# A change to a kernel

A Trainium2 kernel in raw Bass. Each change is traced through the code before it is run; then its result is given, and at the end why.

## The inputs

From the reference program:

~~~python
D_MODEL = 1024
BATCH = 1
SEQ = 256
DEPTH = 2
GRID_W = 64
CTX_LEN = 256
CHUNK = 128
Q_BLOCK = 128
RET_HEADS = 4
RET_DK = 32
RET_DV = 64
GLA_HEADS = 4
GLA_DK = 32
GLA_DV = 64
GLA_LOWRANK = 16
GLA_TAU = 16.0
DIFF_HEADS = 4
DIFF_DH = 64
ROPE_BASE = 10000.0
D_MIX = RET_HEADS * RET_DV + GLA_HEADS * GLA_DV + 2 * DIFF_HEADS * DIFF_DH
IN_WIDTHS = (RET_HEADS * RET_DK, RET_HEADS * RET_DK, RET_HEADS * RET_DV, RET_HEADS * RET_DV,
             GLA_HEADS * GLA_DK, GLA_HEADS * GLA_DK, GLA_HEADS * GLA_DV, GLA_HEADS * GLA_DV, GLA_LOWRANK,
             2 * DIFF_HEADS * DIFF_DH, 2 * DIFF_HEADS * DIFF_DH, 2 * DIFF_HEADS * DIFF_DH)
N_IN = 3088
N_EXPERTS = 64
TOP_K = 6
N_GROUPS = 8
TOPK_GROUPS = 4
D_EXPERT = 256
D_SHARED = 256
ROUTED_SCALE = 2.5
MOE_BLOCK = 128
EPS = 1e-6
kernel_name = 'hybrid_ret_gla_diffattn_moe_dit_block'
_drawn_inputs = setup_inputs
def setup_inputs(seed: int = 0) -> dict:
    key = jax.random.key(seed)
    ks = jax.random.split(key, 32)
    f32 = jnp.float32
    L, D = DEPTH, D_MODEL
    nrm = lambda k, shape, s: jax.random.normal(k, shape, f32) * s
    gamma = 1.0 - 2.0 ** (-5.0 - jnp.arange(RET_HEADS, dtype=f32))
    ret_logit0 = jnp.log(gamma) - jnp.log1p(-gamma)
    return {
        'x': nrm(ks[0], (BATCH, SEQ, D), 1.0),
        'c': nrm(ks[1], (BATCH, D), 1.0),
        'ctx': nrm(ks[2], (BATCH, CTX_LEN, D), 1.0),
        'c_ctx': nrm(ks[3], (D,), 1.0),
        'w_mod': nrm(ks[4], (L, D, 6 * D), 0.5 * D ** -0.5),
        'b_mod': nrm(ks[5], (L, 6 * D), 0.01),
        'g_pre_mix': 1.0 + nrm(ks[6], (L, D), 0.05),
        'g_post_mix': 1.0 + nrm(ks[7], (L, D), 0.05),
        'g_pre_ffn': 1.0 + nrm(ks[8], (L, D), 0.05),
        'g_post_ffn': 1.0 + nrm(ks[9], (L, D), 0.05),
        'w_in': nrm(ks[10], (L, D, N_IN), D ** -0.5),
        'w_out': nrm(ks[11], (L, D_MIX, D), D_MIX ** -0.5),
        'ret_decay_logit': ret_logit0[None, None, :] + nrm(ks[12], (L, 2, RET_HEADS), 0.1),
        'gla_w_gate': nrm(ks[13], (L, 2, GLA_LOWRANK, GLA_HEADS * GLA_DK), GLA_LOWRANK ** -0.5),
        'gla_b_gate': nrm(ks[14], (L, 2, GLA_HEADS * GLA_DK), 0.1),
        'gla_norm_g': 1.0 + nrm(ks[15], (L, GLA_DV), 0.05),
        'diff_lambda': nrm(ks[16], (L, 4, DIFF_DH), 0.1),
        'diff_norm_g': 1.0 + nrm(ks[17], (L, 2 * DIFF_DH), 0.05),
        'w_router': nrm(ks[18], (L, D, N_EXPERTS), D ** -0.5),
        'router_bias': nrm(ks[19], (L, N_EXPERTS), 0.01),
        'w_exp_gate': nrm(ks[20], (L, N_EXPERTS, D, D_EXPERT), D ** -0.5),
        'w_exp_up': nrm(ks[21], (L, N_EXPERTS, D, D_EXPERT), D ** -0.5),
        'w_exp_down': nrm(ks[22], (L, N_EXPERTS, D_EXPERT, D), D_EXPERT ** -0.5),
        'w_sh_gate': nrm(ks[23], (L, D, D_SHARED), D ** -0.5),
        'w_sh_up': nrm(ks[24], (L, D, D_SHARED), D ** -0.5),
        'w_sh_down': nrm(ks[25], (L, D_SHARED, D), D_SHARED ** -0.5),
    }
def setup_inputs(seed=0):
    import zlib
    import numpy as np
    out = dict(_drawn_inputs(seed))
    spreads = {}
    factors = {}
    for name, (base, spread) in spreads.items():
        noise = np.random.default_rng([zlib.crc32(name.encode()), seed]).standard_normal(out[name].shape)
        drawn = base * np.exp(spread * noise) if base else spread * noise
        out[name] = __import__('jax').numpy.asarray(drawn.astype(out[name].dtype))
    for name, factor in factors.items():
        out[name] = (out[name] * factor).astype(out[name].dtype)
    return out
~~~

## The kernel

This version passes the check below. Parts that the changes do not touch are left out, as marked.

~~~python
import math
from contextlib import ExitStack
import numpy as np
import concourse.bass as bass
from concourse import mybir
D = 1024
P = 128
KO = D // P
DEPTH = 2
SEQ = 256
CTX = 256
TOK = SEQ + CTX
TILES = TOK // P
GRID_W = 64
N_IN = 3088
NE = 64
TOPK = 6
# ... lines 18 to 21 left out
SLOTS = 64
SLOTW = 3 * KO * DE
NSLOT = 4
# ... lines 25 to 27 left out
GLA_SCALE = 32 ** -0.5
DIFF_SCALE = 64 ** -0.5
TAU = 16.0
# ... lines 31 to 36 stand in the diff
    n = tokens * TOPK // SLOTS
    return (n + NSLOT - 1) // NSLOT * NSLOT
def shape_constants():
# ... lines 40 to 43 left out
    def rope(dh):
        quarter, half = dh // 4, dh // 2
        dd = i % dh
        which, w = dd // half, dd % half
# ... lines 48 to 52 left out
        first = w < quarter
# ... lines 54 to 80 left out
    c["zero"] = np.zeros((P, 96), f)
    q = np.arange(SEQ)[None, None, :]
    k = (np.arange(2)[None, :, None] * P + i[:, None, None])
# ... lines 84 to 90 stand in the diff
for _k, _v in CONSTS.items():
    COFF[_k] = (_at, _v.shape[1])
    _at += _v.shape[1]
CWIDTH = _at
def hybrid_block(nc, x, c, ctx, c_ctx, w_mod, b_mod, g_pre_mix, g_post_mix, g_pre_ffn, g_post_ffn,
# ... lines 96 to 98 left out
    f32, u32, i32 = mybir.dt.float32, mybir.dt.uint32, mybir.dt.int32
    ALU, ACT, AX = mybir.AluOpType, mybir.ActivationFunctionType, mybir.AxisListType
    stack = ExitStack()
    sems = {}
    def sem(name):
        if name not in sems:
            sems[name] = stack.enter_context(nc.semaphore(name))
# ... lines 106 to 111 stand in the diff
        wreg = sb("wreg", 2 * SLOTW)
        qkreg = sb("qkreg", SLOTW)
        vreg = sb("vreg", SLOTW)
        areg = sb("areg", SLOTW)
        tmp = sb("tmp", 4096)
# ... lines 117 to 125 left out
        lamt = sb("lamt", DEPTH * 8)
# ... lines 127 to 129 left out
        mskt = sb("mskt", len(LEVELS) * P, mybir.dt.uint8)
        retc = sb("retc", DEPTH * 5 * 4)
        st = sb("st", 512)
# ... lines 133 to 142 stand in the diff
        ngt = sb("ngt", 1, i32, parts=1)
        eps = sb("eps", 1)
        bank = [stack.enter_context(nc.psum_tensor(f"bank{i}", [P, 512], f32)) for i in range(8)]
        def const(name, parts=P):
# ... lines 147 to 154 stand in the diff
        mixT = areg[:, 0:TILES * D].rearrange("p (k t) -> p k t", k=KO)
        slot = [wreg[:, 0:SLOTW], wreg[:, SLOTW:2 * SLOTW], qkreg[:, :], vreg[:, :]]
        qk = qkreg[:, :].rearrange("p (n t) -> p n t", t=TOK)
# ... lines 158 to 177 left out
        full = [sem(f"bank{i}_full") for i in range(8)]
        free = [sem(f"bank{i}_free") for i in range(8)]
        uses, where, turn = [0] * 8, {}, {"g": 0, "l": 0}
        pools = {"g": (0, 1, 2, 3, 4, 5), "l": (6, 7)}
        def bank_of(pe, key, pool="g"):
# ... lines 183 to 189 left out
        def done(ins, key):
            ins.then_inc(full[where[key][0]], 1)
        def product(eng, key):
            b, n = where[key]
            eng.wait_ge(full[b], n + 1)
            return bank[b]
        def release(ins, key):
            ins.then_inc(free[where[key][0]], 1)
        def taken(eng, key):
            b, n = where[key]
            eng.wait_ge(free[b], n + 1)
        def ge(eng, s, v):
            if not (isinstance(v, int) and v <= 0):
                eng.wait_ge(s, v)
        class Chain:
            def __init__(self, eng, name):
                self.eng, self.s, self.n = eng, sem(name), 0
            def __call__(self, ins):
                self.n += 1
                ins.then_inc(self.s, 1)
                self.eng.wait_ge(self.s, self.n)
            def mark(self, ins):
                self.n += 1
                ins.then_inc(self.s, 1)
            def wait(self):
                if self.n:
                    self.eng.wait_ge(self.s, self.n)
        BOOT_LOADS = 28
        def boot(eng):
            eng.wait_ge(sem("boot_loaded"), 16 * BOOT_LOADS)
        def last_use(l, i):
# ... lines 221 to 233 stand in the diff
            else:
                eng.wait_ge(sem(f"x_done{l - 1}"), t + 1)
        @block.tensor
        def _(pe):
            mm, tr = nc.tensor.matmul, nc.tensor.transpose
            boot(pe)
            pe.wait_ge(sem("cond_done"), 1)
            for l in range(DEPTH):
# ... lines 242 to 244 left out
                def loaded(i, n=1):
                    loads[i % 2] += 16 * n
                    pe.wait_ge(sem(f"w{l}_{i % 2}_loaded"), loads[i % 2])
# ... lines 248 to 250 left out
                for k in range(KO):
                    w = loaded(k).rearrange("p (j n k) -> p j n k", j=6, k=KO)
                    for j in range(6):
                        for o in range(KO):
                            at = (j * KO + o) * 2
# ... lines 256 to 457 left out
                def broadcast(j, s, key):
                    for half in range(2):
                        b = bank_of(pe, key + (half,))
                        for i in range(4):
                            last = mm(b[:, i * P:(i + 1) * P], mcol[:, j, half * 4 + i, s:s + 1].to_broadcast([P, P]),
                                      ident, start=True, stop=True)
# ... lines 464 to 509 left out
                done(last, ("rank", l))
                b = bank_of(pe, ("cnt", l))
                for t in range(nt):
# ... lines 513 to 519 stand in the diff
                done(mm(b[:, 0:NE], xcol.to_broadcast([NE, P]), const("exc_b", NE)[:, 0:NE], start=True, stop=True), ("xs", l))
                b = bank_of(pe, ("xe", l))
                done(mm(b[0:NE, 0:1], const("inc_f", NE)[:, 0:NE], xcol, start=True, stop=True), ("xe", l))
# ... lines 523 to 528 left out
                pe.wait_ge(sem(f"shared_h{l}"), 2)
                for t in range(nt):
                    for half in range(2):
                        b = bank_of(pe, ("sd", l, t, half))
                        for m in range(2):
                            last = mm(b[:, :], areg[:, 4096 + m * 512 + t * P:4096 + m * 512 + (t + 1) * P],
# ... lines 535 to 601 stand in the diff
        def _(sp):
            n = [0]
            def load(dst, src):
                n[0] += 1
                sp.dma_start(dst, src).then_inc(sem("boot_loaded"), 16)
# ... lines 607 to 626 left out
            for l in range(DEPTH):
# ... lines 628 to 642 left out
                for k in range(KO):
                    slot_free(k)
                    sp.dma_start(slot[k % 2], w_mod[l].rearrange("(p k) n -> p k n", k=KO)[:, k, :])\
                        .then_inc(sem(f"w{l}_{k % 2}_loaded"), 16)
                for i, (col, width) in enumerate(IN_LOADS):
                    slot_free(KO + i)
                    s = (KO + i) % 2
                    sp.dma_start(slot[s][:, 0:KO * width].rearrange("p (k n) -> p k n", k=KO),
                                 w_in[l].rearrange("(p k) n -> p k n", k=KO)[:, :, col:col + width])\
                        .then_inc(sem(f"w{l}_{s}_loaded"), 16)
                for half in range(2):
                    slot_free(13 + half)
                    s = (13 + half) % 2
                    sp.dma_start(slot[s][:, 0:4096].rearrange("p (k n) -> p k n", k=KO),
                                 w_out[l].rearrange("(p k) n -> p k n", k=KO)[:, :, half * 512:(half + 1) * 512])\
                        .then_inc(sem(f"w{l}_{s}_loaded"), 16)
                slot_free(15)
                for dst, src in ((slot[1][:, 0:2048], w_sh_gate[l].rearrange("(p k) n -> p (k n)", k=KO)),
                                 (slot[1][:, 2048:4096], w_sh_up[l].rearrange("(p k) n -> p (k n)", k=KO)),
                                 (slot[1][:, 4096:6144], w_sh_down[l].rearrange("(p m) n -> p (m n)", m=2))):
                    sp.dma_start(dst, src).then_inc(sem(f"w{l}_1_loaded"), 16)
                def expert(e, j):
# ... lines 665 to 671 stand in the diff
                sp.wait_ge(sem(f"h2_{l}"), nt)
                expert(2, 2)
# ... lines 674 to 677 left out
                with sp.Fori(1, HAND) as g:
                    for j in range(NSLOT):
                        sp.wait_ge(sem(f"down{l}"), (g - 1) * NSLOT + j + 1)
                        expert(g * NSLOT + j, j)
                sp.wait_ge(sem(f"routed{l}"), 1)
                ng = sp.value_load(ngt[0:1, 0:1], min_val=0, max_val=extra_blocks(nt * P) // NSLOT) + NE // NSLOT
                with sp.Fori(HAND, ng) as g:
                    for j in range(NSLOT):
                        e = sp.value_load(tab[0:1, bass.ds(g * NSLOT + j, 1)], min_val=0, max_val=NE - 1)
# ... lines 687 to 695 stand in the diff
            sp.wait_ge(sem("stored"), 32)
        @block.scalar
        def _(act):
            A = nc.scalar.activation
# ... lines 700 to 706 left out
            A(lamt[:, 4:8], lamt[:, 0:4], ACT.Exp).then_inc(sem("boot_exps"), 1)
            act.wait_ge(sem("boot_ready"), 1)
            for l in range(DEPTH):
                nt = nt_of(l)
                ntok = nt * P
                nx = extra_blocks(ntok)
                def copy(out_, in_, key, scale=1.0, func=ACT.Copy):
                    release(A(out_, in_, func, scale=scale), key)
                def root_mean_square(src, junk, s, name):
                    chain(A(junk, src, ACT.Square, accum_out=st[:, s:s + 1]))
                    A(st[:, s + 1:s + 2], st[:, s:s + 1], ACT.Sqrt, scale=1.0 / D, bias=eps[:, 0:1])\
                        .then_inc(sem(name), 1)
# ... lines 719 to 726 left out
                for t in range(TILES):
                    s = 0 if t < 2 else 1
                    for half in range(2):
                        key = ("t1", l, t, half)
                        b = product(act, key)
                        for i in range(4):
                            k = half * 4 + i
                            last = A(hT[:, k, t * P:(t + 1) * P], b[:, i * P:(i + 1) * P], ACT.Identity,
                                     scale=mcol[:, SC1, k, s:s + 1], bias=mcol[:, SH1, k, s:s + 1])
# ... lines 736 to 856 left out
                copy(rsc[:, 0:nt * NE], product(act, ("rt", l))[:, 0:nt * NE], ("rt", l), func=ACT.Sigmoid)
                for m in range(2):
# ... lines 859 to 902 stand in the diff
            TT, TS, STT = V.tensor_tensor, V.tensor_scalar, V.scalar_tensor_tensor
            link = Chain(dve, "dve_chain")
# ... lines 905 to 911 stand in the diff
            TS(small[:, 16:32], retl[:, :], 0.0, None, ALU.min)
            lp = tmp[:, 0:512].rearrange("p (n two a) -> p n two a", two=2, a=64)
            prod4 = tmp[:, 512:768].rearrange("p (n a) -> p n a", a=64)
            link(TT(prod4, lp[:, :, 0, :], lp[:, :, 1, :], ALU.mult))
            total(lamt[:, 0:4], prod4).then_inc(sem("boot_sums"), 1)
# ... lines 917 to 921 left out
            for l in range(DEPTH):
                TT(lamt[:, 8 + l:9 + l], e4[:, l, 1:2], e4[:, l, 0:1], ALU.subtract)
                TS(diffg[:, l * 128:(l + 1) * 128], diffg[:, l * 128:(l + 1) * 128], 1.0 - lam_init(l), None, ALU.mult)
                link(TT(r5[:, l, 0:2, :], zmin[:, l], lnz[:, l], ALU.subtract))
                TS(lamt[:, 8 + l:9 + l], lamt[:, 8 + l:9 + l], -lam_init(l), None, ALU.add)
# ... lines 927 to 939 stand in the diff
                    if t >= 2:
                        product(dve, ("t1", l, t - 2, 1))
# ... lines 942 to 956 left out
                for i, n in enumerate((RQ, RK, 4, 5, 6, 7, 8, 9, 10, 11)):
# ... lines 958 to 964 left out
                    TT(qk[:, n, 0:SEQ], qk[:, n, 0:SEQ], part, ALU.add).then_inc(sem(f"roped{l}"), 1)
                for t in range(TILES):
                    key = ("z", l, t)
                    dve.wait_ge(sem(f"lnz{l}"), t + 1)
# ... lines 969 to 974 stand in the diff
                    release(STT(attd[:, h, 0:nt, :], b[:, 0:ntok].rearrange("p (t a) -> p t a", t=nt), 2.0,
                                ident.unsqueeze(1).to_broadcast([P, nt, P]), ALU.mult, ALU.mult), key)
# ... lines 977 to 1022 left out
                for h in range(4):
# ... lines 1024 to 1033 left out
                    for kt in range(TILES):
                        key = ("rs", l, h, kt)
                        b = product(dve, key)
                        if kt < 2:
                            ins = TT(ratt(h, kt), b[:, 0:SEQ], D4[:, kt, 1, :], ALU.mult)
                        else:
                            at = 1024 + (kt - 2) * 512
                            ins = TT(ratt(h, kt)[:, 0:ntok], b[:, 0:ntok], tmp[:, at:at + ntok], ALU.mult)
# ... lines 1042 to 1107 left out
                row = const("row")
# ... lines 1109 to 1146 left out
                n6 = nt * TOPK
# ... lines 1148 to 1155 left out
                w6, rk, xs, q6, lo = (small[:, 512 + 24 * i:512 + 24 * i + n6] for i in range(5))
# ... lines 1157 to 1161 left out
                for m in range(2):
                    taken(dve, ("sh", l, m, 0))
                    key = ("sh", l, m, 1)
                    b = product(dve, key)
                    ins = TT(areg[:, 4096 + m * 512:4096 + m * 512 + ntok], areg[:, 5120 + m * 512:5120 + m * 512 + ntok],
                             b[:, 0:ntok], ALU.mult)
                    release(ins, key)
                    taken(dve, key)
                    V.tensor_copy(lamt[:, 14:15], lamt[:, 8:9]).then_inc(sem(f"shared_h{l}"), 1)
                b = product(dve, ("rank", l))
                release(TT(PR4, OH, per(b[:, 0:nt * NE], NE).unsqueeze(2).to_broadcast(full4), ALU.mult), ("rank", l))
                taken(dve, ("rank", l))
                link(total(rk, PR3))
                b = product(dve, ("cnt", l))
                release(V.tensor_copy(small[0:NE, 1:2], b[0:NE, 0:1]), ("cnt", l))
# ... lines 1177 to 1187 left out
                TS(small[0:NE, 128:128 + nx], row[0:NE, 0:nx], small[0:NE, 2:3], None, ALU.is_ge).then_inc(sem(f"ended{l}"), 1)
                b = product(dve, ("nx", l))
                release(V.tensor_copy(small[0:1, 3:4], b[0:1, 0:1]), ("nx", l))
# ... lines 1191 to 1202 left out
                    link(STT(q6, rk, float(SLOTS * j), q6, ALU.is_ge, ALU.add))
                STT(lo, q6, -float(SLOTS), rk, ALU.mult, ALU.add)
                link(TT(xs, xs, q6, ALU.add))
# ... lines 1206 to 1261 stand in the diff
                for t in range(nt):
                    s = 0 if t < 2 else 1
                    dve.wait_ge(sem(f"rms4_{l}"), t + 1)
                    link(V.reciprocal(st[:, 40 + t:41 + t], st[:, 25 + 2 * t:26 + 2 * t]))
                    f = areg[:, t * D:(t + 1) * D]
                    link(STT(f, f, st[:, 40 + t:41 + t], qkreg[:, s * D:(s + 1) * D], ALU.mult, ALU.mult))
                    TT(Xt[:, t, :], Xt[:, t, :], f, ALU.add).then_inc(sem(f"x_done{l}"), 1)
        @block.gpsimd
# ... lines 1270 to 1280 stand in the diff
                for t in range(nt):
                    pool.wait_ge(sem(f"h2_{l}"), t + 1)
                    pool.dma_start(h2d[l][t * P:(t + 1) * P, :], tmp[:, (t % 2) * D:(t % 2 + 1) * D])\
                        .then_inc(sem(f"h2_stored{l}"), 16)
                    pool.wait_ge(sem(f"h2_stored{l}"), 16 * (t + 1))
                pool.wait_ge(sem(f"routed{l}"), 1)
# ... lines 1287 to 1323 stand in the diff
def kernel(**inputs):
    import concourse.bacc as bacc
# ... lines 1326 to 1336 left out
~~~

## The check

Each version is built for the chip and then run in the instruction-level simulator with its race detector on. The run must end, and the outputs must be finite and agree with the reference within bounds. A version can fail by a data race, a semaphore race, a deadlock, NaN or inf, wrong values, a read of memory that it has not written, or a refusal by the build. The simulator fills memory that was never written with NaN and refuses most reads of bytes that still belong to an earlier tile.

## Change 1, to the kernel above

~~~diff
--- before.py
+++ after.py
@@ -31,6 +31,7 @@
 ROUTED_SCALE = 2.5
 IN_LOADS = ((0, 768), (768, 768), (1536, 528), (2064, 512), (2576, 512))
 BIG = 1e30
+ROUND = 2.0 ** 23
 def lam_init(layer):
     return 0.8 - 0.6 * math.exp(-0.3 * layer)
 def extra_blocks(tokens):
@@ -84,7 +85,6 @@
     c["dist"] = (q - k).reshape(P, 2 * SEQ).astype(f)
     c["row"] = np.broadcast_to(np.arange(P, dtype=f), (P, P))
     c["tok1"] = (np.arange(TILES)[None, :] * P + i[:, None] + 1).astype(f)
-    c["pad"] = np.stack([i + SEQ * (2 - l) + 1 for l in range(DEPTH)], 1).astype(f)
     return c, np.concatenate(masks, 1).astype(f)
 CONSTS, MASKS = shape_constants()
 COFF, _at = {}, 0
@@ -106,6 +106,8 @@
         return sems[name]
     def sb(name, width, dt=f32, parts=P):
         return stack.enter_context(nc.sbuf_tensor(name, [parts, width], dt))
+    def nt_of(l):
+        return TILES if l < DEPTH - 1 else 2
     with stack:
         X = sb("X", TILES * D)
         hreg = sb("hreg", TILES * D)
@@ -133,10 +135,9 @@
         glrT = areg[0:LOWRANK + 1, 6144 - TOK:6144]
         rsc = hreg[:, 3072:4096]
         small = tmp[:, 3448:4096]
-        idx = sb("idx", NE + extra_blocks(TOK) + NSLOT, u32)
-        wsl = sb("wsl", NE + extra_blocks(TOK) + NSLOT)
-        idxb = sb("idxb", NSLOT, u32)
-        wb = sb("wb", NSLOT)
+        idx = sb("idx", (NE + extra_blocks(TOK) + NSLOT) // 2, u32)
+        idxb = sb("idxb", 2, u32)
+        back = sb("back", TILES * TOPK, u32)
         ei8 = sb("ei8", TILES * 8, u32)
         gi8 = sb("gi8", TILES * 8, u32)
         tab = sb("tab", NE + extra_blocks(TOK), i32, parts=1)
@@ -147,8 +148,15 @@
             at, w = COFF[name]
             return cst[0:parts, at:at + w]
         ident = const("ident")
-        h2d = [nc.dram_tensor(f"h2_rows{l}", (SEQ * (2 - l) + SLOTS, D), f32).ap() for l in range(DEPTH)]
-        accd = [nc.dram_tensor(f"acc_rows{l}", (SEQ * (2 - l) + SLOTS, D), f32).ap() for l in range(DEPTH)]
+        h2d = [nc.dram_tensor(f"h2_rows{l}", (nt_of(l) * P, D), f32).ap() for l in range(DEPTH)]
+        yd = [nc.dram_tensor(f"expert_rows{l}", ((NE + extra_blocks(nt_of(l) * P)) * SLOTS, D), f32).ap()
+              for l in range(DEPTH)]
+        xgb = [hreg[:, i * D:(i + 1) * D] for i in range(2)]
+        xTb = [hreg[:, (2 + i) * D:(3 + i) * D] for i in range(2)]
+        yb = [tmp[:, i * 512:(i + 1) * 512] for i in range(NSLOT)]
+        silub, hidb, hidTb = ([tmp[:, at + i * P:at + (i + 1) * P] for i in range(2)] for at in (2048, 2304, 2560))
+        NBACK = 8
+        backb = [(vreg[:, i * D:(i + 1) * D] if i < 6 else qkreg[:, (i - 4) * D:(i - 3) * D]) for i in range(NBACK)]
         Xt = X[:, :].rearrange("p (t d) -> p t d", t=TILES)
         hT = hreg[:, :].rearrange("p (k t) -> p k t", k=KO)
         mix = hreg[:, :].rearrange("p (t d) -> p t d", t=TILES)
@@ -221,13 +229,8 @@
             return {8: ("v", l, 0, 3), 9: ("v", l, 1, 3), 10: ("qk", l, DQ + 3), 11: ("qk", l, DK + 3),
                     12: ("v", l, 2, 3), 13: ("m", l, 0, nt_of(l) - 1)}[i]
         block = stack.enter_context(nc.Block())
-        def nt_of(l):
-            return TILES if l < DEPTH - 1 else 2
         def streams(l):
             return (0, 1) if l < DEPTH - 1 else (0,)
-        def shared_stored(eng, l):
-            for par in range(2):
-                eng.wait_ge(sem(f"sh_stored{l}_{par}"), 16 * nt_of(l) // 2)
         def x_ready(eng, l, t):
             if l == 0:
                 boot(eng)
@@ -513,7 +516,7 @@
                     last = mm(b[0:NE, 0:1], msk[:, t * NE:(t + 1) * NE], const("ones")[:, 0:1], start=(t == 0), stop=(t == nt - 1))
                 done(last, ("cnt", l))
                 nx = extra_blocks(ntok)
-                nbt = NE + nx + NSLOT
+                npr = (NE + nx + NSLOT) // 2
                 xcol = small[0:NE, 0:1]
                 pe.wait_ge(sem(f"xcol{l}"), 1)
                 b = bank_of(pe, ("xs", l))
@@ -535,67 +538,73 @@
                                       wd[:, m, half * 512:(half + 1) * 512], start=(m == 0), stop=(m == 1))
                         done(last, ("sd", l, t, half))
                 b = bank_of(pe, ("slot", l), "l")
-                Lh = hreg[:, 1536:3072].rearrange("p (n s) -> p n s", s=SLOTS)
-                for t in range(nt):
-                    pe.wait_ge(sem(f"onehots{l}"), t + 1)
-                    Hh = tmp[:, 2048:2048 + TOPK * 2 * nbt].rearrange("p (k a) -> p k a", k=TOPK)
-                    for k in range(TOPK):
-                        last = mm(b[0:SLOTS, 0:2 * nbt], Lh[:, t * TOPK + k, :], Hh[:, k, :],
-                                  start=(t == 0 and k == 0), stop=(t == nt - 1 and k == TOPK - 1))
-                    if t < nt - 1:
-                        last.then_inc(sem(f"slots_used{l}"), 1)
-                    else:
-                        done(last, ("slot", l))
+                Lh = hreg[:, 0:nt * TOPK * P].rearrange("p (n s) -> p n s", s=P)
+                Hh = tmp[:, 2048:2048 + nt * TOPK * npr].rearrange("p (n a) -> p n a", a=npr)
+                pe.wait_ge(sem(f"onehots{l}"), 1)
+                for i in range(nt * TOPK):
+                    last = mm(b[:, 0:npr], Lh[:, i, :], Hh[:, i, :], start=(i == 0), stop=(i == nt * TOPK - 1))
+                done(last, ("slot", l))
                 for i in range(8):
                     pe.wait_ge(free[i], uses[i])
                 pe.wait_ge(sem(f"routed{l}"), 1)
                 ng = pe.value_load(ngt[0:1, 0:1], min_val=0, max_val=nx // NSLOT) + NE // NSLOT
-                def tokens_T(b, par):
-                    ge(pe, sem(f"gathered{l}_{par}"), (b + 2 - par) * 8)
-                    ge(pe, sem(f"xT_copied{l}"), b - 1)
-                    xg = hreg[0:SLOTS, par * D:(par + 1) * D].rearrange("p (n k) -> p n k", k=KO)
-                    mm(bank[par][:, 0:SLOTS], xg[:, :, 0], ident[0:SLOTS, 0:SLOTS], start=True, stop=True)
+                def tokens_T(q, par):
+                    ge(pe, sem(f"gathered{l}_{par}"), (q + 2 - par) * 8)
+                    ge(pe, sem(f"xT0_copied{l}"), q)
+                    ge(pe, sem(f"xT1_copied{l}"), q)
+                    xg = xgb[par].rearrange("p (n k) -> p n k", k=KO)
+                    mm(bank[0][:, 0:P], xg[:, :, 0], ident, start=True, stop=True)
                     for k in range(1, KO):
-                        last = tr(bank[par][:, k * SLOTS:(k + 1) * SLOTS], xg[:, :, k], ident[0:SLOTS, 0:SLOTS])
+                        last = tr(bank[k // 4][:, k % 4 * P:(k % 4 + 1) * P], xg[:, :, k], ident)
                     last.then_inc(sem(f"xT{l}"), 1)
-                def gate_up(b, g, j):
-                    pe.wait_ge(sem(f"we{l}_{j}_loaded"), (g + 1) * 48)
-                    ge(pe, sem(f"xT_copied{l}"), b + 1)
-                    ge(pe, sem(f"hidden{l}"), b - 1)
-                    w = slot[j][:, 0:4096].rearrange("p (w k n m) -> p w k n m", w=2, k=KO, m=2)
-                    xT = hreg[:, 2048 + (j % 2) * 512:2560 + (j % 2) * 512].rearrange("p (k s) -> p k s", k=KO)
-                    for a in range(2):
+                def gate_up(b, j, ks):
+                    w = slot[j][:, 0:4096].rearrange("p (a k n) -> p a k n", a=2, k=KO)
+                    xT = xTb[j // 2].rearrange("p (k s) -> p k s", k=KO)[:, :, j % 2 * SLOTS:(j % 2 + 1) * SLOTS]
+                    for k in ks:
                         for m in range(2):
-                            for k in range(KO):
-                                last = mm(bank[2 + j % 2][:, (a * 2 + m) * SLOTS:(a * 2 + m + 1) * SLOTS],
-                                          w[:, a, k, :, m], xT[:, k, :], start=(k == 0), stop=(k == KO - 1))
-                    last.then_inc(sem(f"gate_up{l}"), 1)
+                            last = mm(bank[2 + j % 2][m * SLOTS:(m + 1) * SLOTS, 0:2 * P].rearrange("p (a n) -> p a n", a=2),
+                                      xT[:, k, :], w[:, :, k, m * P:(m + 1) * P], start=(k == 0), stop=(k == KO - 1))
+                    return last
+                def hidden_T(b, j):
+                    ge(pe, sem(f"hidden{l}"), b + 1)
+                    ge(pe, sem(f"hidT_copied{l}"), b - 1)
+                    mm(bank[4 + j % 2][:, 0:P], hidb[j % 2], ident, start=True, stop=True).then_inc(sem(f"hidT{l}"), 1)
                 def down(b, j):
-                    ge(pe, sem(f"hidden{l}"), b + 1)
-                    ge(pe, sem(f"y0_out{l}"), b - 1)
-                    ge(pe, sem(f"y1_out{l}"), b - 1)
+                    ge(pe, sem(f"hidT_copied{l}"), b + 1)
+                    ge(pe, sem(f"y_out{l}"), b - 1)
                     w = slot[j][:, 4096:6144].rearrange("p (m n) -> p m n", m=2)
-                    hid = hreg[:, 3072 + (j % 2) * 128:3200 + (j % 2) * 128]
-                    for half in range(2):
-                        for m in range(2):
-                            last = mm(bank[4 + 2 * (j % 2) + half][0:SLOTS, :], hid[:, m * SLOTS:(m + 1) * SLOTS],
+                    for m in range(2):
+                        for half in range(2):
+                            last = mm(bank[6 + j % 2][half * SLOTS:(half + 1) * SLOTS, :], hidTb[j % 2][:, m * SLOTS:(m + 1) * SLOTS],
                                       w[:, m, half * 512:(half + 1) * 512], start=(m == 0), stop=(m == 1))
                     last.then_inc(sem(f"down{l}"), 1)
                 def group(g):
                     for j in range(NSLOT):
                         b = g * NSLOT + j
-                        tokens_T(b + 1, (j + 1) % 2)
-                        gate_up(b, g, j)
-                        if not (isinstance(b, int) and b == 0):
+                        first = isinstance(b, int) and b == 0
+                        if j % 2:
+                            tokens_T(g * 2 + (j + 1) // 2, (j + 1) // 2 % 2)
+                        pe.wait_ge(sem(f"we{l}_{j}_loaded"), (g + 1) * 48)
+                        if j % 2 == 0:
+                            ge(pe, sem(f"xT0_copied{l}"), g * 2 + j // 2 + 1)
+                            ge(pe, sem(f"xT1_copied{l}"), g * 2 + j // 2 + 1)
+                        ge(pe, sem(f"hidden{l}"), b - 1)
+                        gate_up(b, j, range(KO // 2))
+                        if not first:
+                            hidden_T(b - 1, (j - 1) % NSLOT)
+                        gate_up(b, j, range(KO // 2, KO)).then_inc(sem(f"gate_up{l}"), 1)
+                        if not first:
                             down(b - 1, (j - 1) % NSLOT)
                 tokens_T(0, 0)
                 group(0)
                 with pe.Fori(1, ng) as g:
                     group(g)
+                hidden_T(ng * NSLOT - 1, NSLOT - 1)
                 down(ng * NSLOT - 1, NSLOT - 1)
-                pe.wait_ge(sem(f"y0_out{l}"), ng * NSLOT)
-                pe.wait_ge(sem(f"y1_out{l}"), ng * NSLOT)
-                pe.wait_ge(sem(f"xT_copied{l}"), ng * NSLOT + 1)
+                pe.wait_ge(sem(f"y_out{l}"), ng * NSLOT)
+                pe.wait_ge(sem(f"hidT_copied{l}"), ng * NSLOT)
+                pe.wait_ge(sem(f"xT0_copied{l}"), ng * 2 + 1)
+                pe.wait_ge(sem(f"xT1_copied{l}"), ng * 2 + 1)
                 for s in streams(l):
                     broadcast(GT2, s, ("bc", l, GT2, s))
         @block.sync
@@ -665,7 +674,7 @@
                     for at, w in ((0, w_exp_gate), (2048, w_exp_up)):
                         sp.dma_start(slot[j][:, at:at + 2048], w[l, bass.ds(e, 1)].rearrange("o (p k) n -> p (o k n)", k=KO))\
                             .then_inc(sem(f"we{l}_{j}_loaded"), 16)
-                    sp.dma_start(slot[j][:, 4096:6144], w_exp_down[l, bass.ds(e, 1)].rearrange("o (p m) n -> p (o m n)", m=2))\
+                    sp.dma_start(slot[j][:, 4096:6144].rearrange("p (m n) -> p m n", m=2), w_exp_down[l, bass.ds(e, 1)].rearrange("o (m p) n -> p (o m) n", m=2))\
                         .then_inc(sem(f"we{l}_{j}_loaded"), 16)
                 product(sp, ("m", l, 1, nt - 1))
                 expert(0, 0)
@@ -687,9 +696,6 @@
                         sp.wait_ge(sem(f"down{l}"), (g - 1) * NSLOT + j + 1)
                         expert(e, j)
                 ng_prev = ng
-                sp.wait_ge(sem(f"scattered{l}"), ng * NSLOT * 16)
-                sp.dma_start(areg[:, 0:nt * D].rearrange("p (t d) -> p t d", t=nt),
-                             accd[l][0:nt * P, :].rearrange("(t p) d -> p t d", p=P)).then_inc(sem(f"sums{l}"), 16)
             for t in range(2):
                 sp.wait_ge(sem(f"x_done{DEPTH - 1}"), t + 1)
                 sp.dma_start(out[0, t * P:(t + 1) * P, :], Xt[:, t, :]).then_inc(sem("stored"), 16)
@@ -859,44 +865,45 @@
                     key = ("sh", l, m, 0)
                     copy(areg[:, 5120 + m * 512:5120 + m * 512 + ntok], product(act, key)[:, 0:ntok], key, func=ACT.Silu)
                 for t in range(nt):
-                    act.wait_ge(sem(f"h2_stored{l}"), 16 * nt)
-                    if t >= 2:
-                        act.wait_ge(sem(f"sh_stored{l}_{t % 2}"), 16 * (t // 2))
                     for half in range(2):
                         key = ("sd", l, t, half)
-                        copy(tmp[:, (t % 2) * D + half * 512:(t % 2) * D + (half + 1) * 512], product(act, key)[:, :], key)
+                        copy(areg[:, t * D + half * 512:t * D + (half + 1) * 512], product(act, key)[:, :], key)
                     taken(act, ("sd", l, t, 1))
-                    act.dma_start(accd[l][t * P:(t + 1) * P, :], tmp[:, (t % 2) * D:(t % 2 + 1) * D])\
-                        .then_inc(sem(f"sh_stored{l}_{t % 2}"), 16)
-                shared_stored(act, l)
+                act.wait_ge(sem(f"h2_stored{l}"), 16 * nt)
                 act.wait_ge(sem(f"routed{l}"), 1)
                 ng = act.value_load(ngt[0:1, 0:1], min_val=0, max_val=nx // NSLOT) + NE // NSLOT
+                def copy_T(q, par):
+                    ge(act, sem(f"xT{l}"), q + 1)
+                    ge(act, sem(f"gate_up{l}"), 2 * q - 2)
+                    A(xTb[par][:, 0:512], bank[0][:, :], ACT.Copy).then_inc(sem(f"xT0_copied{l}"), 1)
                 def gate(b, j):
                     act.wait_ge(sem(f"gate_up{l}"), b + 1)
                     ge(act, sem(f"hidden{l}"), b - 1)
-                    A(hreg[:, 3328 + (j % 2) * 128:3456 + (j % 2) * 128], bank[2 + j % 2][:, 0:2 * SLOTS], ACT.Silu)\
-                        .then_inc(sem(f"gated{l}"), 1)
-                def y_out(b, j):
-                    ge(act, sem(f"down{l}"), b + 1)
-                    ge(act, sem(f"scattered{l}"), (b - 1) * 16)
-                    ge(act, sem(f"picked{l}"), 2 * (b + 1))
-                    A(tmp[0:SLOTS, (j % 2) * D:(j % 2) * D + 512], bank[4 + 2 * (j % 2)][0:SLOTS, :], ACT.Copy,
-                      scale=wb[0:SLOTS, j:j + 1]).then_inc(sem(f"y0_out{l}"), 1)
+                    A(silub[j % 2], bank[2 + j % 2][:, 0:P], ACT.Silu).then_inc(sem(f"gated{l}"), 1)
+                def store(b, j):
+                    ge(act, sem(f"y_out{l}"), b + 1)
+                    for half in range(2):
+                        act.dma_start(yd[l][bass.ds(b * SLOTS, SLOTS), half * 512:(half + 1) * 512],
+                                      yb[j][half * SLOTS:(half + 1) * SLOTS, :]).then_inc(sem(f"y_stored{l}_{j}"), 16)
                 def group(g):
                     for j in range(NSLOT):
                         b = g * NSLOT + j
+                        if j % 2:
+                            copy_T(g * 2 + (j + 1) // 2, (j + 1) // 2 % 2)
                         gate(b, j)
                         if not (isinstance(b, int) and b == 0):
-                            y_out(b - 1, (j - 1) % NSLOT)
+                            store(b - 1, (j - 1) % NSLOT)
+                copy_T(0, 0)
                 group(0)
                 with act.Fori(1, ng) as g:
                     group(g)
-                y_out(ng * NSLOT - 1, NSLOT - 1)
+                store(ng * NSLOT - 1, NSLOT - 1)
+                act.wait_ge(sem(f"down{l}"), ng * NSLOT)
                 for s in streams(l):
                     read_row(qkreg[:, s * D:(s + 1) * D], ("bc", l, GT2, s))
-                act.wait_ge(sem(f"sums{l}"), 16)
-                for t in range(nt):
-                    root_mean_square(areg[:, t * D:(t + 1) * D], tmp[:, 3072:4096], 24 + 2 * t, f"rms4_{l}")
+                for t in range(nt):
+                    act.wait_ge(sem(f"summed{l}"), t + 1)
+                    root_mean_square(areg[:, t * D:(t + 1) * D], tmp[:, 2048:3072], 24 + 2 * t, f"rms4_{l}")
         @block.vector
         def _(dve):
             V = nc.vector
@@ -905,7 +912,7 @@
             def total(out_, in_):
                 return V.tensor_reduce(out_, in_, AX.X, ALU.add)
             V.memset(eps[:, :], EPS)
-            V.memset(areg[0:SLOTS, 0:D], 0.0).then_inc(sem("zeroed"), 1)
+            V.memset(areg[:, 0:512], 0.0).then_inc(sem("zeroed"), 1)
             boot(dve)
             V.tensor_copy(mskt[:, :], hreg[:, 0:len(LEVELS) * P])
             STT(small[:, 0:16], retl[:, :], -1.0, retl[:, :], ALU.mult, ALU.min)
@@ -927,13 +934,12 @@
                 TS(r5[:, l, 2, :], r5[:, l, 1, :], -1.0, None, ALU.mult)
                 last = TS(r5[:, l, 3:5, :], r5[:, l, 0:2, :], float(SEQ), None, ALU.mult)
             link(last)
-            dve.wait_ge(sem("padded"), 16 * 2 * DEPTH)
             V.tensor_copy(lamt[:, 12:13], lamt[:, 8:9]).then_inc(sem("boot_ready"), 1)
             for l in range(DEPTH):
                 nt = nt_of(l)
                 ntok = nt * P
                 nx = extra_blocks(ntok)
-                nbt = NE + nx + NSLOT
+                npr = (NE + nx + NSLOT) // 2
                 def normalised(t):
                     dve.wait_ge(sem(f"rms1_{l}"), t + 1)
                     link(V.reciprocal(st[:, 32 + t:33 + t], st[:, 2 * t + 1:2 * t + 2]))
@@ -969,6 +975,8 @@
                     b = product(dve, key)
                     a = 1024 + (t % 2) * 512
                     release(STT(la[:, t, :], b[:, 0:256], 0.0, tmp[:, a:a + 256], ALU.min, ALU.subtract), key)
+                if l == 0:
+                    dve.wait_ge(sem("cleared"), 16 * DEPTH)
                 for h in range(4):
                     key = ("gs", l, "d", h)
                     b = product(dve, key)
@@ -1206,56 +1214,74 @@
                 link(STT(per(xs, TOPK), per(xs, TOPK), float(NE - 1), e6, ALU.add, ALU.subtract))
                 link(STT(xs, q6, 0.0, xs, ALU.is_gt, ALU.mult))
                 link(TT(per(xs, TOPK), per(xs, TOPK), e6, ALU.add))
-                Lh = hreg[:, 1536:1536 + n6 * SLOTS].rearrange("p (n s) -> p n s", s=SLOTS)
-                TT(Lh, row[:, 0:SLOTS].unsqueeze(1).to_broadcast([P, n6, SLOTS]), lo.unsqueeze(2).to_broadcast([P, n6, SLOTS]),
-                   ALU.is_equal)
-                Hh = tmp[:, 2048:2048 + TOPK * 2 * nbt].rearrange("p (k a) -> p k a", k=TOPK)
-                for t in range(nt):
-                    if t:
-                        dve.wait_ge(sem(f"slots_used{l}"), t)
-                    shape = [P, TOPK, nbt]
-                    link(TT(Hh[:, :, 0:nbt], row[:, 0:nbt].unsqueeze(1).to_broadcast(shape),
-                            xs[:, t * TOPK:(t + 1) * TOPK].unsqueeze(2).to_broadcast(shape), ALU.is_equal))
-                    link(TT(Hh[:, :, nbt:2 * nbt], Hh[:, :, 0:nbt],
-                            w6[:, t * TOPK:(t + 1) * TOPK].unsqueeze(2).to_broadcast(shape), ALU.mult))
-                    TS(Hh[:, :, 0:nbt], Hh[:, :, 0:nbt], const("tok1")[:, t:t + 1], None, ALU.mult)\
-                        .then_inc(sem(f"onehots{l}"), 1)
+                link(STT(rk, xs, float(SLOTS), lo, ALU.mult, ALU.add))
+                V.tensor_copy(back[:, 0:n6], rk)
+                link(TS(q6, xs, 0.5, -0.25, ALU.mult, ALU.add))
+                link(TS(q6, q6, ROUND, None, ALU.add))
+                link(TS(q6, q6, -ROUND, None, ALU.add))
+                link(STT(lo, q6, -2.0 * SLOTS, rk, ALU.mult, ALU.add))
+                Lh = hreg[:, 0:n6 * P].rearrange("p (n s) -> p n s", s=P)
+                TT(Lh, row[:, :].unsqueeze(1).to_broadcast([P, n6, P]), lo.unsqueeze(2).to_broadcast([P, n6, P]), ALU.is_equal)
+                Hh = tmp[:, 2048:2048 + n6 * npr]
+                H3 = Hh.rearrange("p (n a) -> p n a", a=npr)
+                link(TT(H3, row[:, 0:npr].unsqueeze(1).to_broadcast([P, n6, npr]), q6.unsqueeze(2).to_broadcast([P, n6, npr]),
+                        ALU.is_equal))
+                H4 = Hh.rearrange("p (t a) -> p t a", t=nt)
+                TT(H4, H4, const("tok1")[:, 0:nt].unsqueeze(2).to_broadcast([P, nt, TOPK * npr]), ALU.mult)\
+                    .then_inc(sem(f"onehots{l}"), 1)
                 key = ("slot", l)
                 b = product(dve, key)
-                link(TS(rsc[0:SLOTS, 512:512 + nbt], b[0:SLOTS, 0:nbt], 0.0, const("pad")[0:SLOTS, l:l + 1], ALU.is_equal, ALU.mult))
-                link(STT(rsc[0:SLOTS, 640:640 + nbt], b[0:SLOTS, 0:nbt], -1.0, rsc[0:SLOTS, 512:512 + nbt], ALU.add, ALU.add))
-                release(V.tensor_copy(wsl[0:SLOTS, 0:nbt], b[0:SLOTS, nbt:2 * nbt]), key)
-                V.tensor_copy(idx[0:SLOTS, 0:nbt], rsc[0:SLOTS, 640:640 + nbt]).then_inc(sem(f"routed{l}"), 1)
+                link(TS(rsc[:, 512:512 + npr], b[:, 0:npr], -1.0, 0.0, ALU.add, ALU.max))
+                release(V.tensor_copy(idx[:, 0:npr], rsc[:, 512:512 + npr]), key)
+                taken(dve, key)
+                V.tensor_copy(lamt[:, 14:15], lamt[:, 8:9]).then_inc(sem(f"routed{l}"), 1)
                 dve.wait_ge(sem(f"routed{l}"), 1)
-                shared_stored(dve, l)
+                dve.wait_ge(sem(f"h2_stored{l}"), 16 * nt)
                 ng = dve.value_load(ngt[0:1, 0:1], min_val=0, max_val=nx // NSLOT) + NE // NSLOT
-                def copy_T(b, par):
-                    ge(dve, sem(f"xT{l}"), b + 1)
-                    ge(dve, sem(f"gate_up{l}"), b - 1)
-                    V.tensor_copy(hreg[:, 2048 + par * 512:2560 + par * 512], bank[par][:, :]).then_inc(sem(f"xT_copied{l}"), 1)
+                def copy_T(q, par):
+                    ge(dve, sem(f"xT{l}"), q + 1)
+                    ge(dve, sem(f"gate_up{l}"), 2 * q - 2)
+                    V.tensor_copy(xTb[par][:, 512:1024], bank[1][:, :]).then_inc(sem(f"xT1_copied{l}"), 1)
                 def hidden(b, j):
                     ge(dve, sem(f"gated{l}"), b + 1)
+                    ge(dve, sem(f"hidT{l}"), b - 1)
+                    TT(hidb[j % 2], silub[j % 2], bank[2 + j % 2][:, P:2 * P], ALU.mult).then_inc(sem(f"hidden{l}"), 1)
+                def hidden_T(b, j):
+                    ge(dve, sem(f"hidT{l}"), b + 1)
                     ge(dve, sem(f"down{l}"), b - 1)
-                    TT(hreg[:, 3072 + (j % 2) * 128:3200 + (j % 2) * 128], hreg[:, 3328 + (j % 2) * 128:3456 + (j % 2) * 128],
-                       bank[2 + j % 2][:, 2 * SLOTS:4 * SLOTS], ALU.mult).then_inc(sem(f"hidden{l}"), 1)
-                def y_out(b, j):
+                    V.tensor_copy(hidTb[j % 2], bank[4 + j % 2][:, 0:P]).then_inc(sem(f"hidT_copied{l}"), 1)
+                def y_out(b, g, j):
                     ge(dve, sem(f"down{l}"), b + 1)
-                    ge(dve, sem(f"scattered{l}"), (b - 1) * 16)
-                    ge(dve, sem(f"picked{l}"), 2 * (b + 1))
-                    TS(tmp[0:SLOTS, (j % 2) * D + 512:(j % 2 + 1) * D], bank[5 + 2 * (j % 2)][0:SLOTS, :],
-                       wb[0:SLOTS, j:j + 1], None, ALU.mult).then_inc(sem(f"y1_out{l}"), 1)
+                    ge(dve, sem(f"y_stored{l}_{j}"), g * 32)
+                    V.tensor_copy(yb[j], bank[6 + j % 2][:, :]).then_inc(sem(f"y_out{l}"), 1)
                 def group(g):
                     for j in range(NSLOT):
                         b = g * NSLOT + j
-                        copy_T(b + 1, (j + 1) % 2)
+                        first = isinstance(b, int) and b == 0
+                        if j % 2:
+                            copy_T(g * 2 + (j + 1) // 2, (j + 1) // 2 % 2)
+                        if not first:
+                            hidden_T(b - 1, (j - 1) % NSLOT)
                         hidden(b, j)
-                        if not (isinstance(b, int) and b == 0):
-                            y_out(b - 1, (j - 1) % NSLOT)
+                        if not first:
+                            y_out(b - 1, g if j else g - 1, (j - 1) % NSLOT)
                 copy_T(0, 0)
                 group(0)
                 with dve.Fori(1, ng) as g:
                     group(g)
-                y_out(ng * NSLOT - 1, NSLOT - 1)
+                hidden_T(ng * NSLOT - 1, NSLOT - 1)
+                y_out(ng * NSLOT - 1, ng - 1, NSLOT - 1)
+                for t in range(nt):
+                    taken(dve, ("sd", l, t, 0))
+                    taken(dve, ("sd", l, t, 1))
+                    for k in range(TOPK):
+                        i = t * TOPK + k
+                        dve.wait_ge(sem(f"back{l}_{i % NBACK}"), 16 * (i // NBACK + 1))
+                        f = areg[:, t * D:(t + 1) * D]
+                        ins = STT(f, backb[i % NBACK], w6[:, i:i + 1], f, ALU.mult, ALU.add)
+                        link(ins)
+                        V.tensor_copy(lamt[:, 14:15], lamt[:, 8:9]).then_inc(sem(f"added{l}"), 1)
+                    V.tensor_copy(lamt[:, 14:15], lamt[:, 8:9]).then_inc(sem(f"summed{l}"), 1)
                 for s in streams(l):
                     taken(dve, ("bc", l, GT2, s, 0))
                     taken(dve, ("bc", l, GT2, s, 1))
@@ -1270,11 +1296,12 @@
         def _(pool):
             G = nc.gpsimd
             pool.wait_ge(sem("zeroed"), 1)
+            pool.wait_ge(sem("modded0"), 1)
             for l in range(DEPTH):
-                n = nt_of(l) * P
-                for dst in (h2d[l], accd[l]):
-                    pool.dma_start(dst[n:n + SLOTS, :], areg[0:SLOTS, 0:D]).then_inc(sem("padded"), 16)
-            pool.wait_ge(sem("padded"), 16 * 2 * DEPTH)
+                n = extra_blocks(nt_of(l) * P) * SLOTS // P
+                pool.dma_start(yd[l][NE * SLOTS:, :].rearrange("(p n) (h a) -> p (n h) a", p=P, h=2),
+                               areg[:, 0:512].unsqueeze(1).to_broadcast([P, 2 * n, 512])).then_inc(sem("cleared"), 16)
+                pool.wait_ge(sem("cleared"), 16 * (l + 1))
             for l in range(DEPTH):
                 nt = nt_of(l)
                 nx = extra_blocks(nt * P)
@@ -1287,37 +1314,31 @@
                 ng = pool.value_load(ngt[0:1, 0:1], min_val=0, max_val=nx // NSLOT) + NE // NSLOT
                 def waited():
                     pool.sem_inc(sem(f"turns{l}"), 1)
-                def gather(b, j):
-                    G.tensor_copy(wb[0:SLOTS, j:j + 1], wsl[0:SLOTS, bass.ds(b, 1)]).then_inc(sem(f"picked{l}"), 1)
-                    G.tensor_copy(idxb[0:SLOTS, j:j + 1], idx[0:SLOTS, bass.ds(b, 1)]).then_inc(sem(f"picked{l}"), 1)
-                    ge(pool, sem(f"picked{l}"), 2 * (b + 1))
-                    ge(pool, sem(f"xT{l}"), b - 1)
+                def gather(q, par):
+                    ge(pool, sem(f"xT{l}"), q - 1)
+                    G.tensor_copy(idxb[:, par:par + 1], idx[:, bass.ds(q, 1)]).then_inc(sem(f"picked{l}"), 1)
+                    ge(pool, sem(f"picked{l}"), q + 1)
                     waited()
-                    par = j % 2
-                    G.indirect_dma_start(hreg[0:SLOTS, par * D:(par + 1) * D], None, h2d[l],
-                                         bass.IndirectOffsetOnAxis(ap=idxb[0:SLOTS, j:j + 1], axis=0))\
+                    G.indirect_dma_start(xgb[par], None, h2d[l], bass.IndirectOffsetOnAxis(ap=idxb[:, par:par + 1], axis=0))\
                         .then_inc(sem(f"gathered{l}_{par}"), 16)
-                def scatter(b, j):
-                    ge(pool, sem(f"y0_out{l}"), b + 1)
-                    ge(pool, sem(f"y1_out{l}"), b + 1)
-                    ge(pool, sem(f"scattered{l}"), b * 16)
-                    waited()
-                    par = j % 2
-                    G.indirect_dma_start(accd[l], bass.IndirectOffsetOnAxis(ap=idxb[0:SLOTS, j:j + 1], axis=0),
-                                         tmp[0:SLOTS, par * D:(par + 1) * D], None, compute_op=ALU.add)\
-                        .then_inc(sem(f"scattered{l}"), 16)
-                def group(g):
-                    for j in range(NSLOT):
-                        b = g * NSLOT + j
-                        gather(b + 1, (j + 1) % NSLOT)
-                        if not (isinstance(b, int) and b == 0):
-                            scatter(b - 1, (j - 1) % NSLOT)
                 gather(0, 0)
-                shared_stored(pool, l)
-                group(0)
+                gather(1, 1)
                 with pool.Fori(1, ng) as g:
-                    group(g)
-                scatter(ng * NSLOT - 1, NSLOT - 1)
+                    for par in range(2):
+                        gather(g * 2 + par, par)
+                for par in range(2):
+                    gather(ng * 2 + par, par)
+                for j in range(NSLOT):
+                    pool.wait_ge(sem(f"y_stored{l}_{j}"), ng * 32)
+                for par in range(2):
+                    pool.wait_ge(sem(f"gathered{l}_{par}"), (ng + 1) * 16)
+                pool.wait_ge(sem(f"down{l}"), ng * NSLOT)
+                waited()
+                for i in range(nt * TOPK):
+                    if i >= NBACK:
+                        pool.wait_ge(sem(f"added{l}"), i - NBACK + 1)
+                    G.indirect_dma_start(backb[i % NBACK], None, yd[l], bass.IndirectOffsetOnAxis(ap=back[:, i:i + 1], axis=0))\
+                        .then_inc(sem(f"back{l}_{i % NBACK}"), 16)
 _INS = ['x', 'c', 'ctx', 'c_ctx', 'w_mod', 'b_mod', 'g_pre_mix', 'g_post_mix', 'g_pre_ffn', 'g_post_ffn', 'w_in',
         'w_out', 'ret_decay_logit', 'gla_w_gate', 'gla_b_gate', 'gla_norm_g', 'diff_lambda', 'diff_norm_g',
         'w_router', 'router_bias', 'w_exp_gate', 'w_exp_up', 'w_exp_down', 'w_sh_gate', 'w_sh_up', 'w_sh_down']
~~~

### Trace

1. Hunks in order.
- Constants: `ROUND` added, `pad` removed; `nt_of` moved earlier.
- Buffers: `idx` shrinks to 58 columns; `idxb` 2, `back` 24; `wsl`, `wb` go. `yd` replaces `accd`; views `xgb`, `xTb` (hreg), `yb`, `silub`, `hidb`, `hidTb` (tmp), `backb` (vreg, qkreg).
- PE: one-hot product into a 128-slot by `npr` table; tokens transposed in pairs into banks 0/1; gate/up in banks 2/3; hidden transpose in 4/5; down in 6/7.
- SP: down weights reloaded as `(m p)`; wait on `scattered` and the sums load removed.
- ACT: shared result stays in `areg`; copies bank 0; stores `yd`; junk moves to tmp 2048.
- DVE: `cleared` wait, row ids, pair split, copies, final weighted sum.
- Pool: clears `yd` extras, gathers pairs, gathers back.

2. Sizes. Layer 0: nt=4, n6=24, nx=48, npr=(64+48+4)//2=58; Hh is 24*58=1392, so tmp 2048..3440, below `small` at 3448. Lh is 24*128=3072, so hreg 0..3072, below `rsc`. Layer 1: nx=24, npr=46. Largest ng is 48/4+16=28; the last gather is q=57, the last column of `idx`. The last block is 111, ending at row 7168, the size of `yd`. All fit.

3. Is the pair split exact? `xs*0.5-0.25`, then plus 2^23, minus 2^23. xs=5: 2.25 gives 2. xs=4: 1.75 gives 2. xs=0: 8388607.75 is a tie between 8388607.5 and 8388608; the even one is 8388608, giving 0. Each step is separately linked and written as fp32. `lo = rk - 128*q6` gives 0..127, and `rk = 64*xs+lo` is the row of `yd`. The old `lo` is consumed by the linked `rk` line before being overwritten.

4. Token table: Lh.T @ Hh sums tok+1 at (slot, pair); `-1.0, 0.0, ALU.add, ALU.max` sends an empty slot to token 0, a real row of `h2d`. Junk rows are stored, but `back` names only assigned rows. `idx` is read by Pool after `routed`, incremented after `taken(dve, key)` on the idx copy. Closed.

5. Gather and transpose. Gather q waits `xT >= q-1`, so xgb and idxb of q-2 are finished. PE waits `(q+2-par)*8`: q=0 16, q=1 16, q=2 32, q=3 32, matching one 16 per parity turn. j=1 transposes 2g+1, j=3 transposes 2g+2; the prologue does 0. Last: 2ng, so `xT0_copied` ends at 2ng+1, the value PE waits for. Pool gathers through 2ng+1 and waits `(ng+1)*16` on each parity.

6. xTb reuse: `copy_T(q)` waits gate_up >= 2q-2, i.e. blocks 2q-4 and 2q-3 of pair q-2. ACT alone reads bank 0 and DVE bank 1; PE waits both counters before rewriting. Channel order n*8+k matches the gate weights' `(p k)` rows.

7. Does gate_up's interleaving break accumulation? m=0 writes partitions 0..63 and m=1 64..127 of one bank, each with start at k=0. The Trainium skill's PSUM page states that groups in different 32-partition quadrants of one bank are independent. The hidden transpose in between goes to bank 4/5. The down groups, m outer and half inner, use the same partition split. The answer is no.

8. Layout: gate/up put unit m*128+n at partition m*64+s, column n. Transposed, hidTb is [n, m*64+s]; down uses rows m*128+p, hence the changed `(m p)` load. Consistent.

9. Counters at a middle block b. gate_up needs hidden >= b-1 (b-2 read the bank). hidden needs hidT >= b-1 for hidb. hidden_T(b-1) needs hidden >= b and hidT_copied >= b-2; DVE's copy needs down >= b-2. down(b-1) needs y_out >= b-2. Each but `hidden >= b`, which is for the input of the same block, names the use two blocks earlier. y_out slot j in group g waits `y_stored >= 32*g`; for j=0 it passes g-1 with slot 3, correct. No further store on that slot can be issued until that write, so 32g means all earlier pairs landed.

10. Cycle? PE block b asks DVE for hidden(b-1) and hidT_copied(b-1). DVE does hidden_T(b-1) before hidden(b), so down(b-1) never needs work behind a later gate. ACT store(b-1) follows gate(b); y_out(b-1) follows hidden(b). Epilogue handles the last block on all three. No cycle.

11. tmp overlap: yb covers 0..2048, the h2 rows being stored; DVE waits `h2_stored` 16*nt. silub/hidb/hidTb cover old Hh, read before `routed`. w6 lies at 3960..3984, beyond 2816, and the junk moved off 3072..4096 to 2048..3072, so w6 survives to the sum.

12. Return gather: Pool waits all y_stored, gathered and down, so `yd` is complete and slots 2/3 are dead. backb 6,7 are qkreg 2048..4096; the GT2 rows use 0..2048. i>=8 waits added >= i-7, the release of the same buffer. One semaphore per buffer: 16*(i//8+1). All sums precede the first x_done, so the next layer cannot overwrite backb through x.

13. Does ACT's new areg write meet a live reader? sd products need both shared_h increments, which follow the shared gate/up products; the printed hidden input is at 4096 upward. What else lives in areg 0..4096 during routing is in omitted lines. DVE's add waits `taken` of both sd halves.

14. Removed SP wait: SP may enter layer 1 earlier. Slots 0/1 are not used by backb; `slot_free` and lines 628-642 are left out, though `ng_prev` is kept for them. Output stores still wait x_done.

15. Clearing: areg 0..512 is read by the clear DMAs until DVE waits `cleared` 32 before writing attd. Any earlier writers there other than the `zeroed` memset, and the increment of `modded0`, are in omitted lines. The printed early writes do not name those bytes, except the `zeroed` memset, which Pool waits for.

16. Weighing: indices, counts, quadrants and buffer reuse close in the printed lines. Riskiest new access is the return gather from `yd` into vreg/qkreg; it closes by `pool.wait_ge(sem(f"y_stored{l}_{j}"), ng * 32)` and the `down` wait. What remains is the omitted uses of areg and SP's earlier start. The forecast is a pass.

Verdict before the run: it passes the check (chance of passing: 75 in 100).

### Result

The version failed with a data race.

~~~text
RaceCondition: Single-core race (core 0)
WRITE(lamt) without proper synchronization with prior op WRITE(lamt) which is DVE instruction #723, but this WRITE is only synchronized with DVE instructions through #722.
Prior Instruction I-6806 : DVE TensorCopy wait:S[dve_chain]>=166 out=[dt.float32@lamt_set+14:[[16, 128], [1, 1]]] in=[dt.float32@lamt_set+8:[[16, 128], [1, 1]]]  update:S[added0]++1
Current Instruction I-6807 : DVE TensorCopy out=[dt.float32@lamt_set+14:[[16, 128], [1, 1]]] in=[dt.float32@lamt_set+8:[[16, 128], [1, 1]]]  update:S[summed0]++1
~~~

## Trying a fix

The message names two DVE copies in layer 0 that write the same column, `lamt[:, 14:15]`. I-6806 is instruction #723 and increments `added0`; I-6807 follows it, increments `summed0` and is ordered only through #722. Inside the `k` loop each copy follows `link(ins)`, whose `dve_chain` wait (>=166 here) covers the new STT and everything DVE issued before it, the previous copy included. After `k = 5` there is no further STT: the added `summed` line issues at once behind the sixth copy, and the last link covers only the STT in front of that copy. A repair can order the `summed` copy after the sixth `added` increment, which is number `(t + 1) * TOPK`. DVE can wait on that semaphore, as it does on its own `routed{l}` increment. Column 15 might have unseen users. The other printed flag copies in the new code have a link or wait between them.

~~~diff
--- before.py
+++ after.py
@@ -1282,4 +1282,5 @@
                         link(ins)
                         V.tensor_copy(lamt[:, 14:15], lamt[:, 8:9]).then_inc(sem(f"added{l}"), 1)
+                    dve.wait_ge(sem(f"added{l}"), (t + 1) * TOPK)
                     V.tensor_copy(lamt[:, 14:15], lamt[:, 8:9]).then_inc(sem(f"summed{l}"), 1)
                 for s in streams(l):
~~~

The wait needs 6, 12, 18 and 24 increments in layer 0, exactly those issued before it, and later ones come after it, so it neither hangs nor races. Pool's waits on `added` are unchanged. The next copy in the loop follows a linked STT, which also covers the `summed` copy. The remaining risk is a fault not reached yet: the tail of layer 0, the left-out early start of SP in layer 1, or the values. Chance of passing: 80 in 100.

The patched version passed the check.

The patched version passed, so the added wait orders the `summed{l}` copy after the sixth `added{l}` copy of each token tile, and the check found no second fault behind the first; it was not run on a chip. The patch cures the fault and keeps every part of the change. DVE gives up only issuing the `summed{l}` copy straight behind the `added{l}` copy. ACT could instead wait for `(t + 1) * TOPK` on `added{l}`, which would make the `summed{l}` copy needless.

## Why change 1 failed

The rule that decides the case comes from the check's message: a second DVE write to the same bytes needs a wait or an explicit drain that covers the first, though both are on one engine. Before the change neither the `added{l}` nor the `summed{l}` copy existed, and the printed `shared_h{l}` copies to the same column stood behind a `taken`.

On a chip the code shows no harm: both copies write the same `lamt[:, 8:9]` value to a column that no printed line reads, and the sums were already waited for by `link`.

The trace in hindsight. The gap is in step 12. It rightly checked the `added` counts and the `backb` buffers, but treated the increment as a bare signal. The carrier is `V.tensor_copy(lamt[:, 14:15], lamt[:, 8:9]).then_inc(sem(f"added{l}"), 1)`, a real write to SBUF, and no step followed `lamt` column 14; step 1 does not name it either. That no wait was needed between the signalling copies was assumed.

Step 16 then held that buffer reuse closes in the printed lines and that only omitted lines were left in doubt, while the two uncovered writes stand in the printed lines. Reading past the end of the `k` loop to the next instruction would have shown them.

The kernel before the change has this idiom in the `shared_h{l}` loop, but there `release(ins, key)` and `taken(dve, key)` stand before each copy, so a wait on a later DVE instruction covers the previous copy. Step 4's `routed{l}` copy is likewise preceded by `taken(dve, key)`. The counts recomputed in steps 2, 3, 5, 9 and 12 hold.

To carry over. When a change signals a semaphore through a dummy copy into scratch, list the copy's destination as a written buffer, and check before every write to it, the first one after a loop included, that a wait covers the previous write, even on the same engine.
